# Rework of the once-only rewrite of the activation upper-half operands (`x_form3`): its scratch buffer, its engine and its place in the event schedule

A Trainium2 kernel in Tile, reviewed for correctness before it was run.

## The reference

~~~python
import jax, jax.numpy as jnp
from jax import lax
import numpy as np
D_MODEL = 2048
BATCH = 1
SEQ = 512
DEPTH = 1
CHUNK = 64
N_MIXERS = 2
EPS = 1e-6
SSM_EXPAND = 2
D_INNER = SSM_EXPAND * D_MODEL
SSM_HEADDIM = 64
SSM_HEADS = D_INNER // SSM_HEADDIM
SSM_GROUPS = 8
SSM_HEADS_PER_GROUP = SSM_HEADS // SSM_GROUPS
SSM_STATE = 128
SSM_CONV = 4
SSD_CHUNK = CHUNK
CONV_DIM = D_INNER + 2 * SSM_GROUPS * SSM_STATE
SSM_IN = D_INNER + CONV_DIM + SSM_HEADS
DT_MIN = 1e-3
DT_MAX = 1e-1
POOL_EXPAND = 2
D_POOL = POOL_EXPAND * D_MODEL
POOL_WINDOWS = (2, 4, 8, 16)
POOL_GROUPS = len(POOL_WINDOWS)
POOL_GROUP_DIM = D_POOL // POOL_GROUPS
kernel_name = "hybrid_ssd_multiscale_pool_trunk"
def rmsnorm(x, g):
    xf = x.astype(jnp.float32)
    y = xf * lax.rsqrt(jnp.mean(xf * xf, axis=-1, keepdims=True) + EPS)
    return (y * g.astype(jnp.float32)).astype(x.dtype)
def causal_depthwise_conv(x, w, b):
    k_taps = w.shape[0]
    length = x.shape[1]
    xp = jnp.pad(x, ((0, 0), (k_taps - 1, 0), (0, 0)))
    y = b
    for k in range(k_taps):
        y = y + xp[:, k:k + length] * w[k]
    return y
def ssd_chunked_scan(xdt, a_dt, bm, cm):
    bsz, length, g, r, p = xdt.shape
    n = bm.shape[-1]
    n_chunks = length // SSD_CHUNK
    def to_chunks(t):
        t = t.reshape((bsz, n_chunks, SSD_CHUNK) + t.shape[2:])
        return jnp.moveaxis(t, 1, 0)
    mask = jnp.tril(jnp.ones((SSD_CHUNK, SSD_CHUNK), dtype=bool))[None, :, :, None, None]
    def step(state, inp):
        xc, ac, bc, cc = inp
        cs = jnp.cumsum(ac, axis=1)
        seg = cs[:, :, None] - cs[:, None, :]
        decay = jnp.exp(jnp.where(mask, seg, -jnp.inf))
        cb = jnp.einsum("blgn,bsgn->blsg", cc, bc)
        y_diag = jnp.einsum("blsg,blsgr,bsgrp->blgrp", cb, decay, xc)
        y_off = jnp.einsum("blgn,bgrpn,blgr->blgrp", cc, state, jnp.exp(cs))
        last = cs[:, -1]
        w_in = jnp.exp(last[:, None] - cs)
        new_state = state * jnp.exp(last)[..., None, None] + jnp.einsum(
            "bsgn,bsgr,bsgrp->bgrpn", bc, w_in, xc)
        return new_state, y_diag + y_off
    state0 = jnp.zeros((bsz, g, r, p, n), jnp.float32)
    _, ys = lax.scan(step, state0, (to_chunks(xdt), to_chunks(a_dt), to_chunks(bm), to_chunks(cm)))
    return jnp.moveaxis(ys, 0, 1).reshape(bsz, length, g, r, p)
def ssm_mixer(h, w_in, conv_w, conv_b, dt_bias, a_log, d_skip, norm_g, w_out):
    bsz, length, _ = h.shape
    g, r, p, n = SSM_GROUPS, SSM_HEADS_PER_GROUP, SSM_HEADDIM, SSM_STATE
    proj = h @ w_in
    z = proj[..., :D_INNER]
    xbc = proj[..., D_INNER:D_INNER + CONV_DIM]
    dt = proj[..., D_INNER + CONV_DIM:]
    xbc = jax.nn.silu(causal_depthwise_conv(xbc, conv_w, conv_b)).astype(jnp.float32)
    xs = xbc[..., :D_INNER].reshape(bsz, length, g, r, p)
    bm = xbc[..., D_INNER:D_INNER + g * n].reshape(bsz, length, g, n)
    cm = xbc[..., D_INNER + g * n:].reshape(bsz, length, g, n)
    dt = jax.nn.softplus(dt.astype(jnp.float32) + dt_bias.astype(jnp.float32))
    dt = dt.reshape(bsz, length, g, r)
    a = -jnp.exp(a_log.astype(jnp.float32)).reshape(g, r)
    y = ssd_chunked_scan(xs * dt[..., None], dt * a, bm, cm)
    y = y + d_skip.astype(jnp.float32).reshape(g, r, 1) * xs
    y = y.reshape(bsz, length, D_INNER) * jax.nn.silu(z.astype(jnp.float32))
    y = rmsnorm(y, norm_g)
    return y.astype(h.dtype) @ w_out
def pool_mixer(h, w_in, w_group, scale, w_out):
    bsz, length, _ = h.shape
    proj = h @ w_in
    u = proj[..., :D_POOL].astype(jnp.float32).reshape(bsz, length, POOL_GROUPS, POOL_GROUP_DIM)
    gate = proj[..., D_POOL:].astype(jnp.float32)
    cs = jnp.cumsum(u, axis=1)
    pos = jnp.arange(1, length + 1, dtype=jnp.int32)
    means = []
    for gi, win in enumerate(POOL_WINDOWS):
        c = cs[:, :, gi]
        shifted = jnp.pad(c, ((0, 0), (win, 0), (0, 0)))[:, :length]
        cnt = jnp.minimum(pos, win).astype(jnp.float32)[None, :, None]
        means.append((c - shifted) / cnt)
    mixed = jnp.stack(means, axis=2) - u
    mixed = jnp.einsum("blgc,gcd->blgd", mixed, w_group.astype(jnp.float32))
    mixed = mixed.reshape(bsz, length, D_POOL) * scale.astype(jnp.float32)
    y = mixed * jax.nn.silu(gate)
    return y.astype(h.dtype) @ w_out
def setup_inputs(seed: int = 0) -> dict:
    key = jax.random.key(seed)
    ks = jax.random.split(key, 20)
    n_a = (DEPTH + N_MIXERS - 1) // N_MIXERS
    n_b = DEPTH // N_MIXERS
    f32 = jnp.float32
    x = jax.random.normal(ks[0], (BATCH, SEQ, D_MODEL), f32)
    ln_g = 1.0 + 0.05 * jax.random.normal(ks[1], (DEPTH, D_MODEL), f32)
    final_g = 1.0 + 0.05 * jax.random.normal(ks[2], (D_MODEL,), f32)
    ssm_w_in = jax.random.normal(ks[3], (n_a, D_MODEL, SSM_IN), f32) * D_MODEL ** -0.5
    ssm_conv_w = jax.random.normal(ks[4], (n_a, SSM_CONV, CONV_DIM), f32) * SSM_CONV ** -0.5
    ssm_conv_b = 0.01 * jax.random.normal(ks[5], (n_a, CONV_DIM), f32)
    u_dt = jax.random.uniform(ks[6], (n_a, SSM_HEADS), f32)
    dt0 = jnp.exp(u_dt * (np.log(DT_MAX) - np.log(DT_MIN)) + np.log(DT_MIN))
    ssm_dt_bias = dt0 + jnp.log(-jnp.expm1(-dt0))
    ssm_a_log = jnp.log(jax.random.uniform(ks[7], (n_a, SSM_HEADS), f32, 1.0, 16.0))
    ssm_d = 1.0 + 0.1 * jax.random.normal(ks[8], (n_a, SSM_HEADS), f32)
    ssm_norm_g = 1.0 + 0.05 * jax.random.normal(ks[9], (n_a, D_INNER), f32)
    ssm_w_out = jax.random.normal(ks[10], (n_a, D_INNER, D_MODEL), f32) * D_INNER ** -0.5
    pool_w_in = jax.random.normal(ks[11], (n_b, D_MODEL, 2 * D_POOL), f32) * D_MODEL ** -0.5
    pool_w_group = jax.random.normal(ks[12], (n_b, POOL_GROUPS, POOL_GROUP_DIM, POOL_GROUP_DIM), f32) * POOL_GROUP_DIM ** -0.5
    pool_scale = 1.0 + 0.1 * jax.random.normal(ks[13], (n_b, D_POOL), f32)
    pool_w_out = jax.random.normal(ks[14], (n_b, D_POOL, D_MODEL), f32) * D_POOL ** -0.5
    return {"x": x, "ln_g": ln_g, "final_g": final_g,
            "ssm_w_in": ssm_w_in, "ssm_conv_w": ssm_conv_w, "ssm_conv_b": ssm_conv_b,
            "ssm_dt_bias": ssm_dt_bias, "ssm_a_log": ssm_a_log, "ssm_d": ssm_d,
            "ssm_norm_g": ssm_norm_g, "ssm_w_out": ssm_w_out,
            "pool_w_in": pool_w_in, "pool_w_group": pool_w_group,
            "pool_scale": pool_scale, "pool_w_out": pool_w_out}
def reference(x, ln_g, final_g, ssm_w_in, ssm_conv_w, ssm_conv_b, ssm_dt_bias, ssm_a_log,
              ssm_d, ssm_norm_g, ssm_w_out, pool_w_in, pool_w_group, pool_scale, pool_w_out):
    for i in range(DEPTH):
        j = i // N_MIXERS
        hn = rmsnorm(x, ln_g[i])
        if i % N_MIXERS == 0:
            x = x + ssm_mixer(hn, ssm_w_in[j], ssm_conv_w[j], ssm_conv_b[j], ssm_dt_bias[j],
                              ssm_a_log[j], ssm_d[j], ssm_norm_g[j], ssm_w_out[j])
        else:
            x = x + pool_mixer(hn, pool_w_in[j], pool_w_group[j], pool_scale[j], pool_w_out[j])
    return rmsnorm(x, final_g)
_drawn_inputs = setup_inputs
def setup_inputs(seed=0):
    import zlib
    import numpy as np
    out = dict(_drawn_inputs(seed))
    spreads = {}
    factors = {'ssm_conv_b': 5.767}
    for name, (base, spread) in spreads.items():
        noise = np.random.default_rng([zlib.crc32(name.encode()), seed]).standard_normal(out[name].shape)
        drawn = base * np.exp(spread * noise) if base else spread * noise
        out[name] = __import__('jax').numpy.asarray(drawn.astype(out[name].dtype))
    for name, factor in factors.items():
        out[name] = (out[name] * factor).astype(out[name].dtype)
    return out
~~~

## The kernel before

This version passed the check below.

~~~python
from contextlib import ExitStack
import numpy as np
import concourse.bass as bass
import concourse.tile as tile
from concourse import mybir
from concourse._compat import with_exitstack
from concourse.masks import make_identity
F32 = mybir.dt.float32
F32R = mybir.dt.float32r
AF = mybir.ActivationFunctionType
ALU = mybir.AluOpType
MANUAL = {mybir.EngineType.PE, mybir.EngineType.SP, mybir.EngineType.Pool}
P = 128
L = 512
DM = 2048
KT = DM // P
DI = 4096
G = 8
H = 64
HD = 64
NC = L // P
UPG = 4
NU = G * UPG
EPS = 1e-6
KH = KT // 2
LH = L // 2
@with_exitstack
def mamba_layer(ctx: ExitStack, tc: tile.TileContext, d: dict, out: bass.AP):
    nc = tc.nc
    V, S, T, Q = nc.vector, nc.scalar, nc.tensor, nc.gpsimd
    sl = slice(None)
    ctx.enter_context(tc.manual_schedule(engines=MANUAL))
    const = ctx.enter_context(tc.tile_pool(name="const", bufs=1))
    wp = ctx.enter_context(tc.tile_pool(name="wp", bufs=3))
    dram = ctx.enter_context(tc.tile_pool(name="dram", bufs=1, space=bass.MemoryType.DRAM))
    def psum(name, bufs):
        return tc.tile_pool(name=name, bufs=bufs, space=bass.MemoryType.PSUM)
    ps_mm = ctx.enter_context(psum("ps_mm", 2))
    ph1 = ExitStack()
    sp = ph1.enter_context(tc.tile_pool(name="ssd", bufs=1))
    phx = ExitStack()
    xp = phx.enter_context(tc.tile_pool(name="xhat", bufs=1, side="right"))
    ps_q = ph1.enter_context(psum("ps_q", 1))
    ps_s = ph1.enter_context(psum("ps_s", 2))
    ps_tr = ph1.enter_context(psum("ps_tr", 1))
    ps_yd = ph1.enter_context(psum("ps_yd", 1))
    ps_yo = ph1.enter_context(psum("ps_yo", 1))
    lng = const.tile([P, KT], F32, name="lng")
    S.dma_start(lng, d["lng"])
    one = const.tile([P, 1], F32, name="one")
    V.memset(one, 1.0)
    S.activation(one, one, AF.Identity)
    par = const.tile([P, 48 * 5 + 2 * NU], F32, name="par")
    convw = par[:, 0:192].rearrange("p (t k) -> p t k", k=4)
    convb = par[:, 192:240]
    dskip = par[:, 240:240 + NU]
    ng = par[:, 240 + NU:240 + 2 * NU]
    dab = const.tile([P, 2 * H], F32, name="dab")
    dtb, expa = dab[:, 0:H], dab[:, H:2 * H]
    RB = {"ra": 3, "rb": 1, "rc": 2}
    def load_piece(src, shape, name="ra"):
        raw = wp.tile(shape, F32, name=name, bufs=RB[name])
        nc.sync.dma_start(raw, src)
        return raw
    def split_piece(raw, shape, pool, names=("hi", "lo"), bufs=None):
        hi = pool.tile(shape, F32R, name=names[0], bufs=bufs)
        lo = pool.tile(shape, F32R, name=names[1], bufs=bufs)
        S.copy(out=hi, in_=raw)
        V.tensor_tensor(out=lo, in0=raw, in1=hi, op=ALU.subtract)
        return hi, lo
    def rsqrt_small(dst, ssq, pool, n, width, tag, bufs=1):
        v = pool.tile([P, width], F32, name=f"{tag}_v", bufs=bufs)
        V.tensor_scalar(out=v, in0=ssq, scalar1=1.0 / n, scalar2=EPS, op0=ALU.mult, op1=ALU.add)
        r = pool.tile([P, width], F32, name=f"{tag}_r", bufs=bufs)
        S.activation(r, v, AF.Sqrt)
        V.reciprocal(r, r)
        t = pool.tile([P, width], F32, name=f"{tag}_t", bufs=bufs)
        V.tensor_tensor(out=t, in0=r, in1=r, op=ALU.mult)
        V.tensor_tensor(out=t, in0=t, in1=v, op=ALU.mult)
        V.tensor_scalar(out=t, in0=t, scalar1=-0.5, scalar2=1.5, op0=ALU.mult, op1=ALU.add)
        V.tensor_tensor(out=dst, in0=r, in1=t, op=ALU.mult)
    yscr = [dram.tile([P, UPG, L], F32, name=f"yscr{g}") for g in range(G)]
    cscr = dram.tile([H, L], F32, name="cscr")
    escr = dram.tile([H, 2 * P], F32, name="escr")
    NPL = 8
    seq = [(("B", 0), ("C", 0))]
    for u in range(NU):
        if u % UPG == 2 and u + 2 < NU:
            seq.append((("B", u // UPG + 1), ("C", u // UPG + 1)))
        seq.append((("x", u), ("z", u)))
    plain = [s for pair in (seq[0], seq[1], seq[2], seq[3]) for s in pair]
    quads = seq[NPL // 2:]
    tile_of = {"z": 0, "x": 32, "B": 64, "C": 72}
    QS = 28
    at = {s: i * KT for i, s in enumerate(plain)}
    for i, pair in enumerate(quads):
        for s in pair:
            at[s] = NPL * KT + i * QS
    END = NPL * KT + len(quads) * QS
    WSH = [P, 8, P]
    OSH = [P, 2, L]
    blocks = [[0], [1]] + [[p, p + 1] for p in range(2, 16, 2)]
    wo_order = [(p, s) for blk in blocks[:-1] for s in range(4) for p in blk]
    def wo_src(p, s):
        return d["wo"][p // 2, s, :, p % 2 * 2:p % 2 * 2 + 2, :]
    pieces = {}
    opieces = {}
    rtag = ("ra", "ra", "rb", "rc")
    def w_half(s, half):
        kind, i = s
        return d["wi"][tile_of[kind] + i, :, half * 8:half * 8 + 8, :]
    def get_piece(n):
        if n < 2 * NPL and n not in pieces:
            pieces[n] = split_piece(load_piece(w_half(plain[n // 2], n % 2), WSH, rtag[n % 4]), WSH, wp)
    def get_out(n, name="ra"):
        if n < len(wo_order) and n not in opieces:
            opieces[n] = split_piece(load_piece(wo_src(*wo_order[n]), OSH, name), OSH, op if n % 4 == 3 else wp)
    xh = xp.tile([P, KT, L], F32R, name="xh")
    xl = xp.tile([P, KT, L], F32R, name="xl")
    SSH = [P, 4, LH]
    xr = sp.tile([P, L + 3], F32, name="xr")
    def load_x(k2):
        raw = xp.tile([P, 2, L], F32, name=f"s{k2}")
        n = 2 if k2 else 1
        for j in range(0, 2, n):
            nc.sync.dma_start(raw[:, j:j + n, :], d["xT"][:, 2 * k2 + j:2 * k2 + j + n, :])
        return raw
    def split_x(k2, raw):
        for j in range(2):
            k = 2 * k2 + j
            S.activation(xh[:, k, :], raw[:, j, :], AF.Identity, scale=lng[:, k:k + 1])
            V.scalar_tensor_tensor(out=xl[:, k, :], in0=raw[:, j, :], scalar=lng[:, k:k + 1],
                                   in1=xh[:, k, :].bitcast(F32), op0=ALU.mult, op1=ALU.subtract)
    sx = const.tile([P, L], F32, name="sx")
    sqs = []
    def square_x(k2, raw):
        for j in range(2):
            S.activation(raw[:, j, :], raw[:, j, :], AF.Square)
            sqs.append(raw[:, j, :])
            add_x(2 * k2 + j)
    def add_x(k):
        if k == 1:
            Q.tensor_tensor(out=sx, in0=sqs[0], in1=sqs[1], op=ALU.add)
        elif k > 1:
            Q.tensor_tensor(out=sx, in0=sx, in1=sqs[k], op=ALU.add)
    def mm_k(ps, w, k8, k):
        hi, lo = w
        T.matmul(ps, hi[:, k8, :], xh[:, k, :], start=k == 0, stop=False)
        T.matmul(ps, hi[:, k8, :], xl[:, k, :], start=False, stop=False)
        T.matmul(ps, lo[:, k8, :], xh[:, k, :], start=False, stop=k == KT - 1)
    ps_bc = [ps_yo.tile([P, L], F32, name="yo"), ps_yd.tile([P, L], F32, name="yd")]
    w0, raws, xraw = {}, {}, {}
    def bc_raw(t, half):
        raws[t, half] = wp.tile(WSH, F32, name=rtag[2 * half + t], bufs=RB[rtag[2 * half + t]])
        names, bufs = (("h1h", "h1l"), 1) if t and half else (("hi", "lo"), None)
        w0[t, half] = [wp.tile(WSH, F32R, name=n, bufs=bufs) for n in names]
    def bc_load(t, half, c):
        nc.sync.dma_start(raws[t, half][:, c, :], w_half(plain[t], half)[:, c, :])
    def bc_split(t, half, c):
        raw, (hi, lo) = raws[t, half], w0[t, half]
        S.copy(out=hi[:, c, :], in_=raw[:, c, :])
        V.tensor_tensor(out=lo[:, c, :], in0=raw[:, c, :], in1=hi[:, c, :], op=ALU.subtract)
    q0, q1 = slice(0, 4), slice(4, 8)
    for t in range(2):
        bc_raw(t, 0)
    bc_load(0, 0, q0)
    xraw[0] = load_x(0)
    bc_load(1, 0, q0)
    xraw[1] = load_x(1)
    bc_load(0, 0, q1)
    bc_load(1, 0, q1)
    xraw[2] = load_x(2)
    for k in range(KT):
        if k == 0:
            bc_split(0, 0, q0)
            split_x(0, xraw[0])
            bc_split(1, 0, q0)
        elif k % 2 == 0:
            split_x(k // 2, xraw[k // 2])
        if k % 2 == 0 and k:
            square_x(k // 2 - 1, xraw.pop(k // 2 - 1))
        if k == 2:
            for t in range(2):
                bc_split(t, 0, q1)
            xraw[3] = load_x(3)
        if k == 4:
            for t in range(2):
                bc_raw(t, 1)
                bc_load(t, 1, sl)
                if t == 0:
                    xraw[4] = load_x(4)
            xraw[5] = load_x(5)
        if k == 6:
            for t in range(2):
                bc_split(t, 1, q0)
            xraw[6] = load_x(6)
            xraw[7] = load_x(7)
        if k == 8:
            for t in range(2):
                bc_split(t, 1, q1)
        if k == 10:
            nc.sync.dma_start(par, d["par"])
            get_piece(4)
            nc.sync.dma_start(dab, d["dab"].partition_broadcast(P))
        if k == 12:
            get_piece(5)
        if k == KT - 1:
            square_x(KT // 2 - 1, xraw.pop(KT // 2 - 1))
        for t in range(2):
            mm_k(ps_bc[t], w0[t, k // 8], k % 8, k)
    ident = const.tile([P, P], F32, name="ident")
    make_identity(nc, ident)
    mask = const.tile([P, 3, P], F32, name="mask")
    Q.memset(mask, 1.0)
    for i in (0, 1):
        Q.affine_select(out=mask[:, i, :], in_=mask[:, i, :], compare_op=ALU.is_ge, fill=0.0, base=0,
                        pattern=[[1, P]], channel_multiplier=-1)
    tri = mask[:, 0, :]
    ones = const.tile([P, P], F32, name="ones")
    Q.memset(ones, 1.0)
    Q.memset(xr[:, 0:3], 0.0)
    rtok = const.tile([P, NC], F32, name="rtok")
    rbc = const.tile([P, L], F32, name="rbc")
    def x_norm():
        pssq = ps_tr.tile([P, L], F32, name="tr")
        for c in range(NC):
            T.matmul(pssq[:, c:c + 1], sx[:, c * P:(c + 1) * P], ones[:, 0:1], start=True, stop=True)
        rsqrt_small(rtok, pssq[:, 0:NC], const, DM, NC, "rx")
        diag = sp.tile([P, NC, P], F32, name="z", bufs=2)
        for c in range(NC):
            V.tensor_scalar(out=diag[:, c, :], in0=ident, scalar1=rtok[:, c:c + 1], scalar2=None, op0=ALU.mult)
        def rest():
            prb = ps_tr.tile([P, L], F32, name="tr")
            for c in range(NC):
                T.matmul(prb[:, c * P:(c + 1) * P], ones, diag[:, c, :], start=True, stop=True)
            V.tensor_copy(out=rbc, in_=prb)
        return rest
    dt = const.tile([P, NC, H], F32, name="dt")
    cs = const.tile([P, NC, H], F32, name="cs")
    nwl = const.tile([P, NC, H], F32, name="nwl")
    win = const.tile([P, 2, H], F32, name="win")
    dts = {}
    def dt_load():
        wd = load_piece(d["wdt"], [P, KT, HD], "rb")
        wa = [sp.tile([P, KT // 2, P], F32R, name=n) for n in ("csb", "m")]
        for i in range(2):
            c = slice(i * 8, i * 8 + 8)
            S.copy(out=wa[i][:, :, 0:H], in_=wd[:, c, :])
            V.tensor_tensor(out=wa[i][:, :, H:P], in0=wd[:, c, :], in1=wa[i][:, :, 0:H], op=ALU.subtract)
        dts["w"] = wa
    def dt_mm():
        ps = ps_tr.tile([P, L], F32, name="tr")
        for k in range(KT):
            w = dts["w"][k // 8][:, k % 8, :]
            T.matmul(ps, w, xh[:, k, :], start=k == 0, stop=False)
            T.matmul(ps, w, xl[:, k, :], start=False, stop=k == KT - 1)
        dr = sp.tile([P, L], F32, name="sn")
        V.tensor_tensor(out=dr, in0=ps, in1=rbc, op=ALU.mult)
        dts["r"] = dr
    def dt_softplus():
        pt = ps_tr.tile([P, NC, P], F32, name="tr")
        for c in range(NC):
            T.transpose(pt[:, c, :], dts["r"][:, c * P:(c + 1) * P], ident)
        t0 = sp.tile([P, NC, H], F32, name="z", bufs=2)
        t1 = sp.tile([P, NC, H], F32, name="bt", bufs=2)
        t2 = sp.tile([P, NC, H], F32, name="z", bufs=2)
        V.tensor_tensor(out=t0, in0=pt[:, :, 0:H], in1=dtb.unsqueeze(1).to_broadcast([P, NC, H]), op=ALU.add)
        V.tensor_tensor(out=t0, in0=pt[:, :, H:P], in1=t0, op=ALU.add)
        V.scalar_tensor_tensor(out=t1, in0=t0, scalar=-1.0, in1=t0, op0=ALU.mult, op1=ALU.max)
        S.activation(t1, t1, AF.Exp, scale=-1.0)
        V.tensor_scalar(out=t2, in0=t1, scalar1=2.0, scalar2=None, op0=ALU.add)
        V.reciprocal(t2, t2)
        V.tensor_tensor(out=t1, in0=t1, in1=t2, op=ALU.mult)
        V.tensor_tensor(out=t2, in0=t1, in1=t1, op=ALU.mult)
        q = sp.tile([P, NC, H], F32, name="bt", bufs=2)
        V.tensor_scalar(out=q, in0=t2, scalar1=1.0 / 17, scalar2=None, op0=ALU.mult)
        for n in (15, 13, 11, 9, 7, 5, 3):
            V.scalar_tensor_tensor(out=q, in0=q, scalar=1.0 / n, in1=t2, op0=ALU.add, op1=ALU.mult)
        V.scalar_tensor_tensor(out=q, in0=q, scalar=1.0, in1=t1, op0=ALU.add, op1=ALU.mult)
        V.tensor_scalar(out=t0, in0=t0, scalar1=0.0, scalar2=None, op0=ALU.max)
        V.scalar_tensor_tensor(out=dt, in0=q, scalar=2.0, in1=t0, op0=ALU.mult, op1=ALU.add)
        S.activation(expa, expa, AF.Exp)
        V.scalar_tensor_tensor(out=t1, in0=dt, scalar=-1.0, in1=expa.unsqueeze(1).to_broadcast([P, NC, H]),
                               op0=ALU.mult, op1=ALU.mult)
        dts["a"] = t1
    def dt_sums():
        pc = ps_tr.tile([P, NC, H], F32, name="tr")
        T.matmul(pc, tri, dts["a"], start=True, stop=True)
        V.tensor_copy(out=cs, in_=pc)
        pl = ps_tr.tile([P, NC, H], F32, name="tr")
        T.matmul(pl, ones, dts["a"], start=True, stop=True)
        V.tensor_tensor(out=nwl, in0=pl, in1=cs, op=ALU.subtract)
        V.tensor_tensor(out=win[:, 0, :], in0=nwl[:, 0, :], in1=pl[:, 1, :], op=ALU.add)
        V.tensor_copy(out=win[:, 1, :], in_=nwl[:, 1, :])
        S.activation(win, win, AF.Exp)
    def dt_spread():
        pct = ps_tr.tile([H, NC, P], F32, name="tr")
        for c in range(NC):
            T.transpose(pct[:, c, :], cs[:, c, :], ident)
        cst = sp.tile([H, NC, P], F32, name="sn")
        V.tensor_copy(out=cst, in_=pct)
        nc.sync.dma_start(cscr, cst.rearrange("h c l -> h (c l)"))
        ec = sp.tile([H, 2, P], F32, name="m")
        S.activation(ec[:, 0, :], cst[:, 2, :], AF.Exp)
        S.activation(ec[:, 1, :], cst[:, 3, :], AF.Exp, bias=cst[:, 2, P - 1:P])
        nc.sync.dma_start(escr, ec.rearrange("h c l -> h (c l)"))
    def conv_silu(t, name):
        ca = sp.tile([P, L], F32, name=name, bufs=2)
        V.tensor_scalar(out=ca, in0=xr[:, 3:L + 3], scalar1=convw[:, t, 3:4], scalar2=convb[:, t:t + 1],
                        op0=ALU.mult, op1=ALU.add)
        for k in range(3):
            V.scalar_tensor_tensor(out=ca, in0=xr[:, k:k + L], scalar=convw[:, t, k:k + 1], in1=ca,
                                   op0=ALU.mult, op1=ALU.add)
        S.activation(ca, ca, AF.Silu)
        return ca
    def normed(ps):
        V.tensor_tensor(out=xr[:, 3:L + 3], in0=ps, in1=rbc, op=ALU.mult)
    def split(src, shape, name, bufs=1):
        hi = sp.tile(shape, F32R, name=name + "h", bufs=bufs)
        lo = sp.tile(shape, F32R, name=name + "l", bufs=bufs)
        S.copy(out=hi, in_=src)
        V.tensor_tensor(out=lo, in0=src, in1=hi, op=ALU.subtract)
        return hi, lo
    gr = [dict() for _ in range(G)]
    un = [dict() for _ in range(NU)]
    def g_b(g):
        gr[g]["B"] = conv_silu(32 + g, "bc")
    def g_bt(g):
        pbt = ps_tr.tile([P, 2, P], F32, name="tr")
        for c in range(2):
            T.transpose(pbt[:, c, :], gr[g]["B"][:, c * P:(c + 1) * P], ident)
        Bt = sp.tile([P, 2, P], F32, name="bt", bufs=2)
        S.copy(out=Bt, in_=pbt)
        gr[g]["Bt"] = Bt
    def g_c(g):
        gr[g]["C"] = conv_silu(40 + g, "bc")
        gr[g]["Cs"] = split(gr[g]["C"][:, LH:L], [P, LH], "cst", 2)
    def g_cb(g, i):
        if i == 0:
            gr[g]["cbm"] = sp.tile([P, 2, 3, P], F32, name="cbm")
        B, C = gr[g]["B"], gr[g]["C"]
        pcb = ps_tr.tile([P, 3, P], F32, name="tr")
        s0 = slice(i * 2 * P, i * 2 * P + P)
        s1 = slice(i * 2 * P + P, (i + 1) * 2 * P)
        T.matmul(pcb[:, 0::2, :], B[:, s0], C[:, i * 2 * P:(i + 1) * 2 * P], start=True, stop=True)
        T.matmul(pcb[:, 1, :], B[:, s1], C[:, s1], start=True, stop=True)
        V.tensor_tensor(out=gr[g]["cbm"][:, i], in0=pcb, in1=mask, op=ALU.mult)
    def u_load(u):
        csb = sp.tile([P, 2, L], F32, name="csb")
        nc.sync.dma_start(csb, cscr[2 * u:2 * u + 2, :].partition_broadcast(P))
        ecs = sp.tile([P, 2 * P], F32, name="ecs", bufs=3)
        for hh in range(2):
            nc.sync.dma_start(ecs[hh * HD:hh * HD + HD, :], escr[2 * u + hh, :].partition_broadcast(HD))
        un[u]["csb"], un[u]["ecs"] = csb, ecs
    def u_decay(u):
        csb, h0, cbm = un[u]["csb"], 2 * u, gr[u // UPG]["cbm"]
        m = sp.tile([P, 2, 6, P], F32, name="m")
        for i in range(2):
            for hh in range(2):
                h = h0 + hh
                la = csb[:, hh, i * 2 * P:i * 2 * P + P]
                lb = csb[:, hh, i * 2 * P + P:(i + 1) * 2 * P]
                S.activation(m[:, i, hh, :], la, AF.Relu, scale=-1.0, bias=cs[:, 2 * i, h:h + 1])
                S.activation(m[:, i, 2 + hh, :], lb, AF.Relu, scale=-1.0, bias=cs[:, 2 * i + 1, h:h + 1])
                S.activation(m[:, i, 4 + hh, :], lb, AF.Exp, bias=nwl[:, 2 * i, h:h + 1])
        S.activation(m[:, :, 0:4, :], m[:, :, 0:4, :], AF.Exp, scale=-1.0)
        m6 = m.rearrange("p c (b h) l -> p (c b) h l", h=2)
        V.tensor_tensor(out=m6, in0=m6, op=ALU.mult,
                        in1=cbm.rearrange("p c b l -> p (c b) l").unsqueeze(2).to_broadcast([P, 6, 2, P]))
        un[u]["m"] = m
    def u_x(u):
        un[u]["xs"] = conv_silu(u, "xs")
    def u_xt(u):
        xs, h0 = un[u]["xs"], 2 * u
        pt = ps_tr.tile([P, NC, 2, HD], F32, name="tr")
        for c in range(NC):
            T.transpose(pt[:, c], xs[:, c * P:(c + 1) * P], ident)
        xd = sp.tile([P, NC, 2, HD], F32, name="xd")
        V.tensor_tensor(out=xd, in0=pt, in1=dt[:, :, h0:h0 + 2].unsqueeze(3).to_broadcast([P, NC, 2, HD]),
                        op=ALU.mult)
        xw = sp.tile([P, 2, 2, HD], F32, name="xw")
        V.tensor_tensor(out=xw, in0=xd[:, 0:2],
                        in1=win[:, :, h0:h0 + 2].unsqueeze(3).to_broadcast([P, 2, 2, HD]), op=ALU.mult)
        un[u]["xd"], un[u]["xw"] = xd, xw
    def u_state(u):
        pyo = ps_yo.tile([P, 3, P], F32, name="yo")
        Bt, xw = gr[u // UPG]["Bt"], un[u]["xw"]
        for c in range(2):
            T.matmul(pyo[:, 2, :], Bt[:, c, :], xw[:, c].rearrange("p h d -> p (h d)"), start=c == 0, stop=c == 1)
        un[u]["sts"] = split(pyo[:, 2, :], [P, P], "sts")
        un[u]["pyo"] = pyo
    def u_yd(u):
        pyd = ps_yd.tile([P, 2, 2 * P], F32, name="yd")
        xs, x, m = un[u]["xs"], un[u]["xd"], un[u]["m"]
        for i in range(2):
            for hh in range(2):
                r = slice(hh * HD, hh * HD + HD)
                T.matmul(pyd[r, i, :], x[:, 2 * i, hh, :], m[:, i, hh::4, :],
                         start=i == 0, stop=False, skip_group_check=True)
            for hh in range(2):
                r = slice(hh * HD, hh * HD + HD)
                T.matmul(pyd[r, i, P:2 * P], x[:, 2 * i + 1, hh, :], m[:, i, 2 + hh, :],
                         start=False, stop=i == 1, skip_group_check=True)
        y = xs
        V.scalar_tensor_tensor(out=y, in0=xs, scalar=dskip[:, u:u + 1], in1=pyd.rearrange("p c l -> p (c l)"),
                               op0=ALU.mult, op1=ALU.add)
        un[u]["y"] = y
    def u_yo(u):
        y, ecs, z = un[u]["y"], un[u]["ecs"], un[u]["z"]
        pyo = un[u]["pyo"].rearrange("p b l -> p (b l)")[:, 0:2 * P]
        (ah, al), (bh, bl) = un[u]["sts"], gr[u // UPG]["Cs"]
        T.matmul(pyo, ah, bh, start=True, stop=False)
        T.matmul(pyo, ah, bl, start=False, stop=False)
        T.matmul(pyo, al, bh, start=False, stop=True)
        V.tensor_tensor(out=ecs, in0=pyo, in1=ecs, op=ALU.mult)
        V.tensor_tensor(out=y[:, 2 * P:L], in0=y[:, 2 * P:L], in1=ecs, op=ALU.add)
        V.tensor_tensor(out=y, in0=y, in1=z, op=ALU.mult)
        nc.sync.dma_start(yscr[u // UPG][:, u % UPG, :], y)
        if u == 0:
            S.activation(sx, y, AF.Square)
        else:
            S.activation(z, y, AF.Square)
            V.tensor_tensor(out=sx, in0=sx, in1=z, op=ALU.add)
    lo_, hi_ = slice(0, LH), slice(LH, L)
    form = {}
    def x_forms(g, j):
        k = 4 * g + 2 * j
        n1, n2 = [(sp if n in ("csb", "m") else wp).tile([P, 2, L], F32, name=n, bufs=1)
                  for n in (("csb", "m"), ("h1h", "h1l"))[j]]
        for n, k0 in ((n1, k), (n2, KH + k)):
            nc.sync.dma_start(n, d["xT"][:, k0:k0 + 2, :])
            for i in range(2):
                S.activation(n[:, i, :], n[:, i, :], AF.Identity, scale=lng[:, k0 + i:k0 + i + 1])
        if j == 0:
            for f, s in ((1, 0), (2, 4), (4, 8)):
                form[f, g] = [xp.tile(SSH, F32R, name=f"s{s + 2 * g + i}") for i in range(2)]
        jj = slice(2 * j, 2 * j + 2)
        t = wp.tile([P, 2, 2, LH], F32, name="rc", bufs=2)
        t1, t2 = t[:, 0], t[:, 1]
        def put(f, t, sign=1.0):
            hi, lo = [x[:, jj, :] for x in form[f, g]]
            if sign > 0:
                S.copy(out=hi, in_=t)
                V.tensor_tensor(out=lo, in0=t, in1=hi, op=ALU.subtract)
            else:
                S.activation(hi, t, AF.Identity, scale=-1.0)
                V.scalar_tensor_tensor(out=lo, in0=t, scalar=-1.0, in1=hi, op0=ALU.mult, op1=ALU.subtract)
        Q.tensor_tensor(out=t1, in0=n2[:, :, hi_], in1=n1[:, :, hi_], op=ALU.subtract)
        Q.tensor_tensor(out=t2, in0=t1, in1=n1[:, :, lo_], op=ALU.add)
        put(1, t1)
        Q.tensor_tensor(out=t1, in0=t2, in1=n2[:, :, lo_], op=ALU.subtract)
        put(2, t2, -1.0)
        put(4, t1)
    def x_form3(j):
        kk = slice(2 * j, 2 * j + 2)
        h, lo = xh[:, kk, hi_], xl[:, kk, hi_]
        t = sp.tile([P, 2, LH], F32, name="sn")
        Q.tensor_tensor(out=t, in0=xh[:, kk, lo_], in1=h, op=ALU.subtract)
        Q.tensor_tensor(out=t, in0=t, in1=xl[:, kk, lo_], op=ALU.add)
        Q.tensor_tensor(out=t, in0=t, in1=lo, op=ALU.subtract)
        S.copy(out=h, in_=t)
        V.tensor_tensor(out=lo, in0=t, in1=h, op=ALU.subtract)
    def q_split(n, f, own=False):
        raw = qs[n][f]
        qs[n, f] = split_piece(raw, WSH, wp, *((("h1h", "h1l"), 1) if own else ()))
    def q_load(n, f, half, tile_, name):
        qs.setdefault(n, {})[f] = load_piece(w_half(quads[n][tile_], half), WSH, name)
    def q_fetch(n, f, old, half, tile_):
        raw = qs[n][old]
        nc.gpsimd.dma_start(raw, w_half(quads[n][tile_], half), accum_op=ALU.add)
        qs[n][f] = raw
    def q_add(n, f, old, other):
        raw = qs[n][old]
        V.tensor_tensor(out=raw, in0=raw, in1=qs[n][other], op=ALU.add)
        qs[n][f] = raw
    qs = {}
    def q_events(n):
        b = NPL * KT + n * QS
        e = 0 if n else 14
        for o, f, a in ((-38 - e, q_load, ("R11", 0, 0, "ra")), (-23 - e, q_split, ("R11", True)),
                        (-23 - e, q_fetch, ("T1", "R11", 0, 1)), (-3 - e // 2, q_split, ("T1",)),
                        (-12 - e // 2, q_load, ("R22", 1, 1, "rc")), (1 - e // 2, q_add, ("T2", "T1", "R22")),
                        (5, q_split, ("R22",)), (9, q_split, ("T2",)),
                        (-8, q_load, ("R21", 1, 0, "rc")), (12, q_add, ("T4", "T2", "R21")),
                        (13, q_split, ("R21",)),
                        (-7, q_load, ("R12", 0, 1, "rb")), (-7, q_fetch, ("T3", "R12", 1, 1)),
                        (17, q_split, ("T3",)), (29 if n < len(quads) - 1 else 24, q_split, ("T4",))):
            add(b + o, f, n, *a)
    def operand(f, k):
        if f in (1, 2, 4):
            return [x[:, k % 4, :] for x in form[f, k // 4]]
        k0, tt = {11: (0, lo_), 3: (0, hi_), 12: (KH, lo_), 22: (KH, hi_)}[f]
        return [x[:, k0 + k, tt] for x in (xh, xl)]
    def product(ps, w, f, first, step):
        for k in range(KH):
            if k % 2 == 0:
                run(step + k // 2)
            hi, lo = w()
            ah, al = operand(f, k)
            T.matmul(ps, hi[:, k, :], ah, start=first and k == 0, stop=False, skip_group_check=True)
            T.matmul(ps, hi[:, k, :], al, start=False, stop=False, skip_group_check=True)
            T.matmul(ps, lo[:, k, :], ah, start=False, stop=k == KH - 1, skip_group_check=True)
    def pair(n, prev):
        b = NPL * KT + n * QS
        (kp, ip), (kq, iq) = quads[n]
        s_, r_ = ps_s.tile([P, L], F32, name="S")[:, lo_], ps_q.tile([P, LH], F32, name="R")
        sn = sp.tile([P, 2, LH], F32, name="sn")
        zq = xr[:, 3:L + 3] if kq == "C" else sp.tile([P, L], F32, name="z", bufs=2)
        W = lambda f: lambda: qs[n, f]
        product(s_, W("R11"), 11, True, b)
        A = ps_mm.tile([P, L], F32, name="mm")
        S.copy(out=A[:, lo_], in_=s_)
        product(r_, W("T1"), 1, True, b + 4)
        S.copy(out=sn[:, 1, :], in_=r_)
        if prev:
            prev(b + 8)
        else:
            for i in range(8, 12):
                run(b + i)
        product(r_, W("R22"), 4, False, b + 12)
        product(s_, W("T2"), 2, False, b + 16)
        S.copy(out=sn[:, 0, :], in_=s_)
        V.tensor_tensor(out=zq[:, lo_], in0=r_, in1=sn[:, 0, :], op=ALU.add)
        product(A[:, lo_], W("R21"), 12, False, b + 20)
        product(s_, W("T3"), 3, False, b + 24)
        V.tensor_tensor(out=zq[:, hi_], in0=s_, in1=sn[:, 1, :], op=ALU.add)
        S.copy(out=A[:, hi_], in_=s_)
        if kq == "C":
            V.scalar_tensor_tensor(out=zq, in0=zq, scalar=-1.0, in1=rbc, op0=ALU.mult, op1=ALU.mult)
            g_c(iq)
        else:
            V.tensor_tensor(out=zq, in0=zq, in1=rbc, op=ALU.mult)
            S.activation(zq, zq, AF.Silu, scale=-1.0)
            un[iq]["z"] = zq
        def last(step):
            product(A[:, hi_], W("T4"), 22, False, step)
            normed(A)
            (g_b if kp == "B" else u_x)(ip)
            qs.pop(n)
        return last
    ev = {}
    def add(step, f, *a):
        ev.setdefault(step, []).append((f, a))
    for g in range(1, G):
        add(at["B", g] + (30 if ("B", g) in plain else 60), g_bt, g)
        for i in range(2):
            add(at["x", 4 * g] + 30 + 4 * i, g_cb, g, i)
    ramp = [[66, 71, 58, 75, 87, 92], [56, 65, 50, 68, 86, 92]]
    for u in range(NU):
        w = ramp[u] if u < len(ramp) else [28, 42, 54, 62, 65, 70]
        for o, f in zip(w, (u_load, u_decay, u_xt, u_state, u_yd, u_yo)):
            add(at["x", u] + o, f, u)
    for n in range(len(quads)):
        q_events(n)
    for i in range(4):
        add(49 + 7 * i, x_forms, i // 2, i % 2)
        add(120 + 4 * i, x_form3, i)
    def run(step):
        for f, a in ev.pop(step, ()):
            f(*a)
    def finish(n, ps):
        kind, i = plain[n]
        if kind == "z":
            z = sp.tile([P, L], F32, name="z", bufs=2)
            V.tensor_tensor(out=z, in0=ps, in1=rbc, op=ALU.mult)
            S.activation(z, z, AF.Silu)
            un[i]["z"] = z
        else:
            normed(ps)
            {"B": g_b, "C": g_c, "x": u_x}[kind](i)
    def load_y(p):
        pool = wp if p % 4 == 0 else fp if p % 4 == 3 else op
        yr = (wp if p == 0 else op).tile([P, 2, L], F32, name="ra" if p == 0 else "yr", bufs=RB["ra"] if p == 0 else 1)
        nc.sync.dma_start(yr, yscr[p // 2][:, p % 2 * 2:p % 2 * 2 + 2, :])
        bufs = 2 if p % 4 in (1, 2) else 1
        h = pool.tile([P, 2, L], F32R, name="h1h" if p % 4 == 0 else "yh", bufs=bufs)
        lo = pool.tile([P, 2, L], F32R, name="h1l" if p % 4 == 0 else "yl", bufs=bufs)
        for j in range(2):
            kk = 2 * p + j
            S.activation(h[:, j, :], yr[:, j, :], AF.Identity, scale=ng[:, kk:kk + 1])
            V.scalar_tensor_tensor(out=lo[:, j, :], in0=yr[:, j, :], scalar=ng[:, kk:kk + 1],
                                   in1=h[:, j, :].bitcast(F32), op0=ALU.mult, op1=ALU.subtract)
        return h, lo
    ys = {}
    def first_y():
        ys[0] = load_y(0)
    add(END - QS + 8, first_y)
    add(END - 9, get_out, 0, "rc")
    add(END - 4, get_out, 1, "rb")
    b0 = 2 * KT
    st = {}
    def norm_a():
        st["rest"] = x_norm()
    def norm_b():
        st["rest"]()
        finish(0, ps_bc[0])
        finish(1, ps_bc[1])
        finish(2, st["x0"])
    add(b0 + 3, dt_load)
    add(b0 + 10, norm_a)
    add(b0 + 16, norm_b)
    add(b0 + 16, dt_mm)
    add(b0 + 44, g_bt, 0)
    add(b0 + 26, dt_softplus)
    add(b0 + 36, g_cb, 0, 0)
    add(b0 + 39, g_cb, 0, 1)
    add(b0 + 56, dt_sums)
    add(b0 + 62, dt_spread)
    for n in range(2, NPL):
        ps = None
        for k in range(KT):
            if k % 8 == 0:
                get_piece(2 * n + k // 8 + 2)
            run(n * KT + k)
            if ps is None:
                ps = (ps_mm.tile([P, L], F32, name="mm") if n % 2 == 0 else
                      ps_s.tile([P, L], F32, name="S"))
            mm_k(ps, pieces[2 * n + k // 8], k % 8, k)
            if k % 8 == 7:
                del pieces[2 * n + k // 8]
        if n == 2:
            st["x0"] = ps
        else:
            finish(n, ps)
    prev = None
    for n in range(len(quads)):
        prev = pair(n, prev)
    prev(END)
    phx.close()
    op = ctx.enter_context(tc.tile_pool(name="op", bufs=1, side="right"))
    acc = [op.tile([P, DM], F32, name=f"acc{t}") for t in range(NC)]
    step = END + 4
    def mm_o(ps, blk, w, t):
        tt = slice(t * P, (t + 1) * P)
        n = 2 * len(blk)
        for k in range(n):
            (hi, lo), (yh, yl) = w[k // 2], ys[blk[k // 2]]
            hi, lo, yh, yl = hi[:, k % 2, :], lo[:, k % 2, :], yh[:, k % 2, tt], yl[:, k % 2, tt]
            T.matmul(ps, yh, hi, start=k == 0, stop=False)
            T.matmul(ps, yh, lo, start=False, stop=False)
            T.matmul(ps, yl, hi, start=False, stop=k == n - 1)
    def y_norm():
        pssq = ps_tr.tile([P, L], F32, name="tr")
        for c in range(NC):
            T.matmul(pssq[:, c:c + 1], sx[:, c * P:(c + 1) * P], ones[:, 0:1], start=True, stop=True)
        rsqrt_small(ry, pssq[:, 0:NC], const, DI, NC, "ry")
    ry = const.tile([P, NC], F32, name="ry")
    ps_o = ps_s
    add(max(ev) + 8, y_norm)
    wlast = []
    def last_piece(i):
        raw = load_piece(wo_src(blocks[-1][i % 2], i // 2), OSH)
        hi = fp.tile(OSH, F32R, name=f"hi{i}") if i < 7 else op.tile(OSH, F32R, name="hi")
        lo = fp.tile(OSH, F32R, name=f"lo{i}") if i < 7 else op.tile(OSH, F32R, name="lo")
        S.copy(out=hi, in_=raw)
        V.tensor_tensor(out=lo, in0=raw, in1=hi, op=ALU.subtract)
        wlast.append((hi, lo))
    fp = None
    n0 = 0
    for kb, blk in enumerate(blocks[:-1]):
        nb = len(blk)
        for s in range(4):
            for t in range(NC):
                if t % 2 == 0 and (nb == 2 or t == 0):
                    get_out(n0 + 2 + t // 2)
                if kb > 3 and s % 2 and t == 1 and len(wlast) < 7:
                    last_piece(len(wlast))
                if kb == 0 and s == 0 and t == 1:
                    ys[1] = load_y(1)
                if s == 2 and t % 2 == 0 and kb and len(blocks[kb + 1]) > t // 2:
                    p = blocks[kb + 1][t // 2]
                    ys[p] = load_y(p)
                for k in range(2 * nb):
                    run(step)
                    step += 1
                c = slice(s * L, (s + 1) * L)
                a = acc[t][:, c]
                if kb == 2 + t:
                    xt = fp.tile([P, L], F32, name="xt", bufs=3)
                    nc.sync.dma_start(xt, d["x"][t * P:(t + 1) * P, c])
                    V.scalar_tensor_tensor(out=a, in0=a, scalar=ry[:, t:t + 1], in1=xt, op0=ALU.mult, op1=ALU.add)
                ps = ps_o.tile([P, L], F32, name="mm" if fp else "S")
                mm_o(ps, blk, [opieces[n0 + i] for i in range(nb)], t)
                if kb == 0:
                    S.copy(out=a, in_=ps)
                elif kb <= t + 1:
                    V.tensor_tensor(out=a, in0=ps, in1=a, op=ALU.add)
                else:
                    V.scalar_tensor_tensor(out=a, in0=ps, scalar=ry[:, t:t + 1], in1=a, op0=ALU.mult, op1=ALU.add)
            for i in range(nb):
                del opieces[n0 + i]
            n0 += nb
            if kb == 1 and s == 1:
                assert not ev
                ph1.close()
                ps_o = ctx.enter_context(psum("ps_o", 6))
                fp = ctx.enter_context(tc.tile_pool(name="fp", bufs=1))
                fg = fp.tile([P, DM], F32, name="fg")
                nc.sync.dma_start(fg, d["fg"].partition_broadcast(P))
    last_piece(7)
    for t in range(NC):
        ss = fp.tile([P, 4], F32, name="ss", bufs=2)
        xg = acc[t - 1] if t else fp.tile([P, DM], F32, name="xg")
        for s in range(4):
            ps = ps_o.tile([P, L], F32, name="mm")
            mm_o(ps, blocks[-1], wlast[2 * s:2 * s + 2], t)
            a = acc[t][:, s * L:(s + 1) * L]
            V.scalar_tensor_tensor(out=a, in0=ps, scalar=ry[:, t:t + 1], in1=a, op0=ALU.mult, op1=ALU.add)
            sq = fp.tile([P, L], F32, name="sq", bufs=2)
            S.activation(sq, a, AF.Square, accum_out=ss[:, s:s + 1])
            V.tensor_tensor(out=xg[:, s * L:(s + 1) * L], in0=a, in1=fg[:, s * L:(s + 1) * L], op=ALU.mult)
        s1 = fp.tile([P, 1], F32, name="s1", bufs=2)
        V.tensor_reduce(out=s1, in_=ss, axis=mybir.AxisListType.X, op=ALU.add)
        ro = fp.tile([P, 1], F32, name="ro", bufs=2)
        rsqrt_small(ro, s1, fp, DM, 1, "ro", 2)
        n = 2 if t < NC - 1 else 4
        for i in range(n):
            c = slice(i * (DM // n), (i + 1) * (DM // n))
            if i < n - 1:
                V.tensor_scalar(out=xg[:, c], in0=xg[:, c], scalar1=ro, scalar2=None, op0=ALU.mult)
            else:
                S.activation(xg[:, c], xg[:, c], AF.Identity, scale=ro)
            (nc.sync, nc.scalar)[i // (n - 1)].dma_start(out[t * P:(t + 1) * P, c], xg[:, c])
def layout(x, ln_g, final_g, w_in, conv_w, conv_b, dt_bias, a_log, dsk, norm_g, w_out):
    c = np.ascontiguousarray
    w = w_in[0]
    return {
        "x": c(x[0]),
        "xT": c(x[0].T.reshape(KT, P, L).transpose(1, 0, 2)),
        "lng": c(ln_g[0].reshape(KT, P).T),
        "fg": c(final_g),
        "wi": c(w[:, :10240].reshape(KT, P, 80, P).transpose(2, 1, 0, 3)),
        "wdt": c(w[:, 10240:].reshape(KT, P, H).transpose(1, 0, 2)),
        "par": c(np.concatenate([conv_w[0].reshape(4, 48, P).transpose(2, 1, 0).reshape(P, 192),
                                 conv_b[0].reshape(48, P).T, np.repeat(dsk[0], HD).reshape(NU, P).T,
                                 norm_g[0].reshape(NU, P).T], axis=1)),
        "dab": c(np.concatenate([dt_bias[0], a_log[0]])),
        "wo": c(w_out[0].reshape(G, 4, P, 4, L).transpose(0, 3, 2, 1, 4)),
    }
def kernel(x, ln_g, final_g, ssm_w_in, ssm_conv_w, ssm_conv_b, ssm_dt_bias, ssm_a_log, ssm_d,
           ssm_norm_g, ssm_w_out, **unused):
    import concourse.bacc as bacc
    from concourse.bass_utils import run_bass_kernel_spmd
    arrays = layout(*[np.asarray(a) for a in (x, ln_g, final_g, ssm_w_in, ssm_conv_w, ssm_conv_b,
                                              ssm_dt_bias, ssm_a_log, ssm_d, ssm_norm_g, ssm_w_out)])
    nc = bacc.Bacc("TRN2", target_bir_lowering=False, num_devices=1, dynamic_dma_scratch_size=1024)
    d = {n: nc.dram_tensor(f"in_{n}", a.shape, mybir.dt.from_np(a.dtype), kind="ExternalInput").ap()
         for n, a in arrays.items()}
    out = nc.dram_tensor("out", (L, DM), F32, kind="ExternalOutput").ap()
    with tile.TileContext(nc) as tc:
        mamba_layer(tc, d, out)
    r = run_bass_kernel_spmd(nc, [{f"in_{n}": a for n, a in arrays.items()}], core_ids=[0])
    return r.results[0]["out"].reshape(1, L, DM)
~~~

## The change

The seven-product scheme needs the difference of the low and high token halves for the first eight contraction tiles, built in place in `xh` and `xl` before the first `T3` product. The change moves its three elementwise ops per call from GpSimd to the Vector engine. It uses the convolution staging buffer `xr` as scratch in place of an `sn` slot, and spreads the four calls over steps 123, 129, 135 and 141. With `sn` no longer needed, the later calls can run while the first pair holds its own `sn` tile.

~~~diff
--- before.py
+++ after.py
@@ -453,12 +453,12 @@
         put(4, t1)
     def x_form3(j):
         kk = slice(2 * j, 2 * j + 2)
         h, lo = xh[:, kk, hi_], xl[:, kk, hi_]
-        t = sp.tile([P, 2, LH], F32, name="sn")
-        Q.tensor_tensor(out=t, in0=xh[:, kk, lo_], in1=h, op=ALU.subtract)
-        Q.tensor_tensor(out=t, in0=t, in1=xl[:, kk, lo_], op=ALU.add)
-        Q.tensor_tensor(out=t, in0=t, in1=lo, op=ALU.subtract)
+        t = xr[:, 3:L + 3].rearrange("p (k l) -> p k l", k=2)
+        V.tensor_tensor(out=t, in0=xh[:, kk, lo_], in1=h, op=ALU.subtract)
+        V.tensor_tensor(out=t, in0=t, in1=xl[:, kk, lo_], op=ALU.add)
+        V.tensor_tensor(out=t, in0=t, in1=lo, op=ALU.subtract)
         S.copy(out=h, in_=t)
         V.tensor_tensor(out=lo, in0=t, in1=h, op=ALU.subtract)
     def q_split(n, f, own=False):
         raw = qs[n][f]
@@ -553,9 +553,9 @@
     for n in range(len(quads)):
         q_events(n)
     for i in range(4):
         add(49 + 7 * i, x_forms, i // 2, i % 2)
-        add(120 + 4 * i, x_form3, i)
+        add(123 + 6 * i, x_form3, i)
     def run(step):
         for f, a in ev.pop(step, ()):
             f(*a)
     def finish(n, ps):
~~~

## The check

The check is the build for the chip, then a run in the instruction-level simulator with its race detector on. The run must end, and the outputs must be finite and agree with the reference within bounds. The ways it can end:

A. it passes
B. a data race: two accesses to the same memory (SBUF, PSUM or DRAM) that nothing orders, a PSUM bank conflict among them
C. a semaphore race: a wait that different increments can meet, or an increment or clear that is not ordered with a wait and can change what the wait sees
D. deadlock or hang: instructions wait on each other for ever, whether the build finds the cycle, the simulator stops, or the run times out
E. NaN or inf turns up in an output or on the way
F. wrong values: finite, but they differ from the reference by more than the check allows
G. a read of memory that was never written or still holds another tile's data, or an access out of bounds
H. the build refuses the kernel: no space, an operand or instruction that the hardware rules do not allow, or a check of the builder such as low-precision accumulation
I. the chip stops the program with an error

## The review, before the run

PE, SP and Pool follow program order. Vector and Scalar are placed by Tile, which tracks dependencies in traced order. So the first question is whether traced order still means the right thing.

**1. Sharing `xr` (highest risk).** `xr[:, 3:L+3]` is written by `normed` and read by `conv_silu`. It also serves as `zq` when `kq == "C"`, and there it stays live across several products.
- `normed(...)` and the following `g_b`/`g_c`/`u_x` are called back to back, in `finish` and in `last`. No `run` can fall between them.
- Step 123 is plain n=7, k=11. The previous use is `finish(6)` (B1), traced after step 111. The next is `finish(7)` (C1), after step 127. `xr` is dead at 123.
- Steps 129, 135 and 141 are b+1, b+7 and b+13 of pair 0. `seq` starts (B0,C0), (x0,z0), (x1,z1), (B1,C1), so `quads[0]` is (x2,z2). Its `zq` is an `sp` tile named `z`, not `xr`.
- The first `normed(A)` is in `last`, traced inside pair 1 after b+8 = 164. The first pair with `kq == "C"` is quad 4, based at 240.
- The zero pad `xr[:, 0:3]` is outside the scratch slice.

**2. Overwriting `xh`/`xl` in the high half.** Call i rewrites k = 2i, 2i+1.
- At step 123 plain n=7 still has k = 11..15 to read, and call 0 rewrites only k = 0, 1. The reads already traced give a WAR wait.
- From step 128 on, plain matmuls are over. `R11` reads `(0, lo_)`, `R21` reads `(KH, lo_)`, `T4` reads `(KH, hi_)`, and `T1`, `R22`, `T2` read `form`. Only `T3` reads `(0, hi_)`, at b+24 = 152, after the last call at 141.
- `dt_mm` ran at step 48, and `x_forms` reloads from `d["xT"]`. Neither needs the old high half later.

**3. Events all fire.** `product` runs `step + k // 2` for even k, so four steps per product. The `else` branch of pair 0 runs b+8..b+11. Steps b+1, b+7 and b+13 are all visited, so `assert not ev` is not disturbed.

**4. Slots and deadlock.** Pair 0 first writes `sn` after `T1`, around b+8, and holds it through `T3`. An `sn` scratch at b+13 would have blocked; the new scratch is not a new slot.
- The remaining `sn` users near here are `cst` (step 94) and then the pair tiles, in order.
- One existing slot wait points forward: `xd` for u=1 (step 114) waits for `u_yd(0)` (step 119). That PE work does not depend on `xr` or `x_form3`, so no cycle closes.
- The new edges run B1 conv → call 0 → C1 `normed`, C1 conv → call 1, and call 3 → the later `normed(A)`. All point forward. C1's `bc` slot belonged to B0/C0, last read at 76 or earlier.

**5. Cross-engine order inside a call.** Vector writes `t`, Scalar copies it to `h`, Vector forms `lo = t - h`. The next call or `normed` rewrites `t`. These are RAW and WAR hazards on tracked tiles. Pool merely loses work, and its accumulate DMAs keep their order.

**6. Shapes, dtypes and legality.** `xr[:, 3:L + 3].rearrange("p (k l) -> p k l", k=2)` is [128, 2, 256], matching `xh[:, kk, lo_]`. The offset is 12 bytes, legal for fp32 under the Trainium skill's SBUF page on operand start alignment. Vector already takes F32R inputs beside F32 ones in `split_piece` and `put`. All operands start at partition 0, so quadrant hazards do not arise. No SBUF is added.

**7. Numerics and uninitialised reads.** The expression, its order and the fp32 arithmetic are unchanged. The first op writes all of `t` before it is read.

The least trusted place is the `xr` sharing between call 0 at 123, `finish(7)` and call 1 at 129. It holds because each producer and consumer group is traced without a gap.

Chances: A 94, B 1, C 0.5, D 1.5, E 0.5, F 1.5, G 0.3, H 0.5, I 0.2.

Forecast: A

## The result

The version passed the check. It also gave the right result on a Trainium2 chip.

## An earlier try

An earlier version of this change deadlocked:

~~~text
DeadlockException: Deadlock detected!
Tile h1h_1383 (needed by I-1385, InstTensorCopy from kernel.py::68) is waiting for a slot of tag 'h1h' (without tag= or offset=, a tile's tag is its name) of pool 'wp' (bufs=1); all of that tag's slots are held by h1h_1150.
Tile sn_1195 (needed by I-1196, InstTensorTensor from kernel.py::458) is waiting for a slot of tag 'sn' (without tag= or offset=, a tile's tag is its name) of pool 'ssd' (bufs=1); all of that tag's slots are held by sn_1084.
Tile hi_1379 (needed by I-1381, InstTensorCopy from kernel.py::68) is waiting for a slot of tag 'hi' (without tag= or offset=, a tile's tag is its name) of pool 'wp' (bufs=3); all of that tag's slots are held by hi_1227, hi_1298, hi_1348.
If the tiles on a line above must be live at the same time, raise bufs= for their tag or give some of them another tag.
  line 750, in kernel: with tile.TileContext(nc) as tc:
~~~

From that version to this one:

~~~diff
--- before.py
+++ after.py
@@ -454,7 +454,7 @@
     def x_form3(j):
         kk = slice(2 * j, 2 * j + 2)
         h, lo = xh[:, kk, hi_], xl[:, kk, hi_]
-        t = sp.tile([P, 2, LH], F32, name="sn")
+        t = xr[:, 3:L + 3].rearrange("p (k l) -> p k l", k=2)
         V.tensor_tensor(out=t, in0=xh[:, kk, lo_], in1=h, op=ALU.subtract)
         V.tensor_tensor(out=t, in0=t, in1=xl[:, kk, lo_], op=ALU.add)
         V.tensor_tensor(out=t, in0=t, in1=lo, op=ALU.subtract)
~~~

## Which parts matter

Each of these was run through the same check:

- the change without its part at lines 457 to 460 (from `t = sp.tile([P, 2, LH], F32, name="sn")`) of the kernel before: deadlocked ("DeadlockException: Deadlock detected! / Tile h1h_1383 (needed by I-1385, InstTensorCopy from kernel.py::68) is waiting for a slot of tag 'h1h' (without tag= or offset=, a tile's tag is its name) of pool 'wp' (bufs=1); all of that tag's slots are held by h1h_1150. / Tile sn_1195 (needed by I-1196, InstTensorTensor from kernel.py::458) is waiting for a slot of tag 'sn' (without tag= or offset=, a tile's tag is its name) of pool 'ssd' (bufs=1); all of that tag's slots are held by sn_1084.")
- the change without its part at lines 557 to 557 (from `add(120 + 4 * i, x_form3, i)`) of the kernel before: passed the check

## Why

Two parts move together here: the scratch of `x_form3` leaves the `sn` tag for `xr`, and the last call moves past the point where the first pair takes its own `sn` slot. The runs show that the second needs the first.

**The `sn` slot.** The tag has one slot in pool `ssd`. Pair 0 starts at b = `NPL * KT` = 128. It calls `sp.tile([P, 2, LH], F32, name="sn")` at its start, but the slot is taken at the first write, `S.copy(out=sn[:, 1, :], in_=r_)`, after the `T1` product has run steps 132 to 135. The slot is released after `V.tensor_tensor(out=zq[:, hi_], in0=s_, in1=sn[:, 1, :], op=ALU.add)`, which follows the `T3` product at 152 to 155.

With `add(123 + 6 * i, x_form3, i)` the calls fall at 123, 129, 135 and 141. The first three come before the pair's first write. The fourth, at 141 = b + 13, is traced inside the `R22` product, after it.

With an `sn` scratch, the order in the code is then this. The holder is the pair's `sn`, written first. The waiter is call 3's `t`, next in the tag. The holder's last reader needs `s_` after `T3`. `T3` reads `operand(3, k)`, which is `xh[:, k, hi_]` and `xl[:, k, hi_]`, and call 3 writes k = 6 and 7 of it. So call 3 waits for the pair's slot, and the pair's slot waits for `T3`, which waits for call 3.

The earlier try (Vector engine, `sn` scratch, new steps) deadlocked. The run without the scratch-and-engine part (GpSimd, `sn` scratch, new steps) printed the same `h1h` and `sn` waits. The engine is therefore not what decides. The tool line names `kernel.py::458`, the first op on the scratch. It does not name the call; the code order does.

The version before put the calls at 120, 124, 128 and 132, all before the pair's first write of `sn`, and passed with the same single slot.

The `h1h` line of the report fits as a consequence. The `R11` splits of quads 1 and 2 are at 133 and 161. The later one waits for the slot, which the earlier one holds until quad 1's `R11` product at 156 to 159, which PE runs after the stalled `T3`. The `hi` line looks like the same stall; it was not traced to a tile.

**Sharing `xr`.** The new `t = xr[:, 3:L + 3].rearrange("p (k l) -> p k l", k=2)` asks for no new slot. It must only fall where `xr` holds nothing needed. `normed` and the `conv_silu` behind it are traced without a gap, in `finish` and in `last`. Call 0 lies between `finish(6)` and `finish(7)`. The other three lie in pair 0, whose `kq` is `z`, so its `zq` is not `xr`. The first pair with `kq == "C"` starts at 240. A call placed between the first write of such a `zq` and `g_c` would spoil C in traced order (not run). The scratch also stops short of the zeros in `xr[:, 0:3]`.

The run with `xr` and the old steps passed, so the scratch passed the check at both sets of steps.

**Overwriting `xh` and `xl` in place.** Call 0, at k = 11 of the last plain product, rewrites only k = 0 and 1, already used. After the rewrite, of the products only `T3` reads the rewritten tiles, and call 3 precedes it. A call 3 later than step 155 would be traced after `T3` read the old values (not run).

**Not settled.** Vector with `sn` at the old steps, and GpSimd with `xr`, were not run. Nothing printed shows whether the change saves time.

## On a chip

The Trainium skill's page "VectorE: DVE Perf Modes" says a VectorE instruction can read stale data from the one just before it when no semaphore stands between them, and `x_form3` now has such a chain on `t`. The waits that Tile emits there are not printed, and nothing printed says whether the race detector judges two ops of one engine. The correct result reported from a Trainium2 chip speaks for the chain, though the number of chip runs is not shown.

## The review in hindsight

The forecast was right. The step that decided it was the slot check: "Pair 0 first writes `sn` after `T1`, around b+8, and holds it through `T3`. An `sn` scratch at b+13 would have blocked; the new scratch is not a new slot." That is the fault of the earlier try, found by comparing 141 with the pair's first write.

The step was right, but one link was left unsaid: "would have blocked" stops short of the cycle. A blocked scratch is only a delay unless the holder's release depends on the waiter. The review had the missing fact in another section, "Only `T3` reads `(0, hi_)`", but did not join the two. It also named the `xr` sharing as the place of least trust. That sharing held in every run printed here; the runs that failed kept the scratch on the `sn` slot at the new steps.

## What to carry to other kernels

When a piece of work is moved later in a schedule, list every single-slot tag it uses and mark where each other tile of that tag is first written and last read. If the work now lands inside such a span, and the span ends only after something that needs the work's result, the build deadlocks; changing the engine does not help. Moving the scratch to a buffer that is idle at those steps removes that slot wait, but then each live span of that buffer has to be checked against the new steps.
